# A change to a kernel

A Trainium2 kernel in raw Bass for eight cores. Each change is traced through the code before it is run; then its result is given, and at the end why.

## The inputs

From the reference program:

~~~python
D_MODEL = 1024
BATCH = 1
SEQ = 1024
DEPTH = 2
CHUNK = 64
N_EVEN = (DEPTH + 1) // 2
N_ODD = DEPTH // 2
D_FF = 4 * D_MODEL
RMS_EPS = 1e-6
RET_WIDTH = D_MODEL // 2
RET_HEADS = 4
RET_HEAD_DIM = RET_WIDTH // RET_HEADS
RET_ROPE_BASE = 10000.0
GN_EPS = 1e-5
POOL_WIDTH = D_MODEL - RET_WIDTH
POOL_WINDOWS = (2, 4, 8, 16)
POOL_GROUPS = len(POOL_WINDOWS)
POOL_GROUP_DIM = POOL_WIDTH // POOL_GROUPS
AB_IN_WIDTH = 4 * RET_WIDTH + POOL_WIDTH
AB_OUT_WIDTH = RET_WIDTH + POOL_WIDTH
ATT_HEADS = 16
ATT_HEAD_DIM = D_MODEL // ATT_HEADS
LEFT_CHUNKS = 8
BAND = (LEFT_CHUNKS + 1) * CHUNK
REL_CLIP = 128
N_REL = 2 * REL_CLIP + 1
NEG_INF = -1e30
kernel_name = "hybrid_retention_pool_chunkattn_trunk"
_drawn_inputs = setup_inputs
def setup_inputs(seed: int = 0) -> dict:
    key = jax.random.key(seed)
    ks = jax.random.split(key, 16)
    f32 = jnp.float32
    def nrm(k, shape, scale):
        return jax.random.normal(k, shape, f32) * scale
    return {
        "x": nrm(ks[0], (BATCH, SEQ, D_MODEL), 1.0),
        "mix_norm": 1.0 + nrm(ks[1], (DEPTH, D_MODEL), 0.05),
        "ffn_norm": 1.0 + nrm(ks[2], (DEPTH, D_MODEL), 0.05),
        "w_ffn_in": nrm(ks[3], (DEPTH, D_MODEL, D_FF), D_MODEL ** -0.5),
        "w_ffn_out": nrm(ks[4], (DEPTH, D_FF, D_MODEL), D_FF ** -0.5),
        "ab_w_in": nrm(ks[5], (N_EVEN, D_MODEL, AB_IN_WIDTH), D_MODEL ** -0.5),
        "ab_gn_gain": 1.0 + nrm(ks[6], (N_EVEN, RET_WIDTH), 0.05),
        "ab_w_pool": nrm(ks[7], (N_EVEN, POOL_GROUPS, POOL_GROUP_DIM, POOL_GROUP_DIM), POOL_GROUP_DIM ** -0.5),
        "ab_pool_scale": 1.0 + nrm(ks[8], (N_EVEN, POOL_WIDTH), 0.1),
        "ab_w_out": nrm(ks[9], (N_EVEN, AB_OUT_WIDTH, D_MODEL), AB_OUT_WIDTH ** -0.5),
        "c_w_qkv": nrm(ks[10], (N_ODD, D_MODEL, 3 * D_MODEL), D_MODEL ** -0.5),
        "c_rel_bias": nrm(ks[11], (N_ODD, ATT_HEADS, N_REL), 0.5),
        "c_w_out": nrm(ks[12], (N_ODD, D_MODEL, D_MODEL), D_MODEL ** -0.5),
        "final_norm": 1.0 + nrm(ks[13], (D_MODEL,), 0.05),
    }
def setup_inputs(seed=0):
    import zlib
    import numpy as np
    out = dict(_drawn_inputs(seed))
    spreads = {}
    factors = {'ab_gn_gain': 2.897, 'c_rel_bias': 2.669}
    for name, (base, spread) in spreads.items():
        noise = np.random.default_rng([zlib.crc32(name.encode()), seed]).standard_normal(out[name].shape)
        drawn = base * np.exp(spread * noise) if base else spread * noise
        out[name] = __import__('jax').numpy.asarray(drawn.astype(out[name].dtype))
    for name, factor in factors.items():
        out[name] = (out[name] * factor).astype(out[name].dtype)
    return out
~~~

## The kernel

This version passes the check below. Parts that the changes do not touch are left out, as marked.

~~~python
from contextlib import ExitStack
import concourse.bass as bass
from concourse import mybir
CORES = 8
P = 128
D = 1024
S = 1024
KT = D // P
OWN = S // CORES
CHUNK = 64
BACK = 8 * CHUNK
WIN = BACK + OWN
PRE = S - WIN
WB, PB = WIN // P, PRE // P
HW = WIN // 2
BANK = 512
# ... lines 17 to 19 left out
HALO = max(POOL_WINDOWS)
EDGE = max(POOL_WINDOWS)
FB = 4
# ... lines 23 to 25 left out
    (j, half) for half in (0, 1) for j in (KT // 2 - 2, KT // 2 - 1)]
RMS_EPS = 1e-6
# ... lines 28 to 31 left out
KB = PB + WB - 1
# ... lines 33 to 42 left out
U_BACK1 = U_IN1 + KT * FB
N_UNITS = U_BACK1 + KT * FB
RAW, SPARE, IN_X, IN_G, ONCE = 4, 2, 4, 2, 4
# ... lines 46 to 48 left out
PARTS = ((0, BANK), (BANK, BANK // 2), (BANK + BANK // 2, BANK // 2))
LAST_PARTS = ((0,), (1, 2))
Y_CUT = 384
# ... lines 52 to 63 left out
MINUS = ("M6", "M7", "M4")
# ... lines 65 to 76 left out
T_PS = T_GN + RET_HEADS
# ... lines 78 to 85 left out
class Chain:
    def __init__(self, eng, sem):
        self.eng, self.sem, self.k = eng, sem, 0
    def link(self, ins):
        ins.then_inc(self.sem, 1)
        self.k += 1
        self.eng.wait_ge(self.sem, self.k)
def is_up(u):
    return U_MLP0 <= u < U_K1 and (u - U_MLP0) // KT % 2 == 0
def whole(n):
    return sum(not is_up(u) for u in range(n))
def places(first, more, skip_up=False):
    free, made, taken, products = [(i, None, N_UNITS) for i in range(first)], first, [], []
    for u in range(N_UNITS):
# ... lines 100 to 108 left out
        free = [(made + i, None, times) for i, times in enumerate(new)] + free
        made += len(new)
        place, before, times = free.pop(0)
# ... lines 112 to 116 left out
SPLIT, HALF_SPLIT = places(SLOTS, {U_IN_G_SLOTS: IN_G_SLOTS * [2], U_KEYS_SLOT: [N_UNITS],
# ... lines 118 to 122 left out
def trunk(nc, weights, x_in, gains_in, small, rot, decay, w_pool, bias_in, gain_in, out):
    with ExitStack() as ctx:
        def sb(name, shape, dt=F32):
            return ctx.enter_context(nc.sbuf_tensor(name, shape, dt))
        def sem(name):
            return ctx.enter_context(nc.semaphore(name))
# ... lines 129 to 144 left out
        T = sb("T", [P, T_ALL])
        gains = sb("gains", [P, 4 * KT])
        warm = sb("warm", [P, P])
        eps = sb("eps", [P, 2])
        spare = sb("spare", [P, D])
        WP, sum5 = spare[:, 0:GROUPS * P], spare[:, D - BANK:D]
# ... lines 151 to 153 left out
        KD = sb("KD", [P, RET_HEADS * KB])
        v_sum = sb("v_sum", [P, (PB + WB) * RET_HEADS])
        row = sb("row", [P, 4 * 2 * PAIRS])
        stat = sb("stat", [P, 8])
        gn_stat = sb("gn_stat", [P, 3 * WB + 1])
        fin = sb("fin", [P, 8])
        m_at = place()
        M = sb("M", [P, 13952])
        PS = ctx.enter_context(nc.psum_tensor("PS", [P, 8, BANK], F32))
        PSf = PS[:, :, :].rearrange("p b n -> p (b n)")
        def m(at, n):
            return M[:, at:at + n]
# ... lines 166 to 174 left out
        state = [a_lo(f"state{h}", k, WB * P) for h, k in enumerate((5, 2, 6, 7))]
# ... lines 176 to 193 left out
        V1 = alias("V1", [P, WB, D], F32, a_at)
        ks_at = a_at + 4 * WB * D
        K_s = [[alias(f"K_s{i}{a}", [P, WIN], F32R, ks_at + 4 * WIN * (2 * i + a)) for a in (0, 1)] for i in (0, 1)]
        K_lo = [alias(f"K_lo{a}", [P, WIN], F32R, ks_at + 4 * WIN * (4 + a)) for a in (0, 1)]
        XT = m(0, D)
        Q_s = [alias(f"Q_s{a}", [P, PAIRS, P], F32R, m_at + 4 * (1024 + D * a)) for a in (0, 1)]
        Q_tok = m(3072, D)
# ... lines 201 to 207 left out
        gain_row = m(8704, D)
        K_in = m(9728, WIN)
        bias = [m(10368 + WIN * i, WIN) for i in range(4)] + [Xf[:, D * IN_X:D * IN_X + WIN]]
        NBIAS = len(bias)
# ... lines 212 to 215 left out
        Y = m(10752, D)
        XG = m(11776, D)
        XS = [m(9728 + BANK * i, BANK) for i in (0, 1)]
        H_hi = alias("H_hi", [P, KT * FB, P], F32R, g_at)
        H_lo = alias("H_lo", [P, KT * FB, P], F32R, g_at + 4 * KT * FB * P)
        more = [[alias(f"more{i}{lo}", [P, D], F32R, a_at + 4 * D * at) for lo, at in enumerate(pair)]
                for i, pair in enumerate(((WB, WB + 1), (0, 1), (2, 3), (WB + 2, WB + 3), (4, WB + 4)))]
        in_g_hi = alias("in_g_hi", [P, IN_G_SLOTS, D], F32R, g_at)
        in_g_lo = alias("in_g_lo", [P, IN_G_SLOTS, D], F32R, g_at + 4 * IN_G_SLOTS * D)
        in_g = alias("in_g", [P, ONCE + IN_G, D], F32, g_at + 8 * IN_G_SLOTS * D)
        def landed_at(u):
# ... lines 227 to 230 left out
            if n < SPARE:
                return (spare[:, :], m(12928, D))[n]
            n -= SPARE
            if n < IN_X:
                return Xf[:, D * n:D * (n + 1)]
# ... lines 236 to 238 left out
        def product_w(x, lo):
            at = BANK * (HALF_SPLIT[x][0] % 2)
            return (W_hi, W_lo)[lo][:, HALF_SPLIT[x][0] // 2, at:at + BANK]
# ... lines 242 to 253 left out
        def up_ps(j, of):
            return PS[:, up_bank(j, of), 0:HW]
        def w_part(u, lo):
            n = SPLIT[u][0]
            if n < SLOTS:
                return (W_hi, W_lo)[lo][:, n, :]
            n -= SLOTS
            if n < IN_G_SLOTS:
                return (in_g_hi, in_g_lo)[lo][:, n, :]
            return more[n - IN_G_SLOTS][lo][:, :]
        raw_landed = [sem(f"raw_landed{i}") for i in range(RAW + SPARE + IN_X + IN_G + ONCE)]
        w_hi, w_lo, unit_done, unit_read = sem("w_hi"), sem("w_lo"), sem("unit_done"), sem("unit_read")
        x_landed = [sem(f"x_landed{i}") for i in range(KT)]
        xp_landed = [sem(f"xp_landed{i}") for i in range(KT)]
        x_again = [sem(f"x_again{i}") for i in (0, 1)]
# ... lines 269 to 274 stand in the diff
        spread_done, r_ready = sem("spread_done"), sem("r_ready")
        v_done, v_read = sem("v_done"), sem("v_read")
        k_rot, k_turned, k_decayed = sem("k_rot"), sem("k_turned"), sem("k_decayed")
        state_done, state_ready = sem("state_done"), sem("state_ready")
        q_rot, q_decayed, gate_sg = sem("q_rot"), sem("q_decayed"), sem("gate_sg")
        score_done, p_ready, pv_done = sem("score_done"), sem("p_ready"), sem("pv_done")
        o_squared, gn_sd = sem("o_squared"), sem("gn_sd")
        gn_inv, o_scaled, ret_turned, gn_done = sem("gn_inv"), sem("o_scaled"), sem("ret_turned"), sem("gn_done")
        head_hi, head_ready = sem("head_hi"), sem("head_ready")
        pooled, mix_done, pool_hi, pool_ready = sem("pooled"), sem("mix_done"), sem("pool_hi"), sem("pool_ready")
# ... lines 285 to 293 left out
        xt_added, xt_sq, xt_sd, xt_inv, xg_ready = (
            sem("xt_added"), sem("xt_sq"), sem("xt_sd"), sem("xt_inv"), sem("xg_ready"))
# ... lines 296 to 305 left out
        gain_landed, out_landed = sem("gain_landed"), sem("out_landed")
        y_ready = [sem("y_ready0"), sem("y_ready1")]
# ... lines 308 to 311 left out
        def window_of(c):
            return PS[:, pair_of(c):pair_of(c) + 2, 0:HW]
# ... lines 314 to 316 left out
        def o_ps(g):
            return PS[:, 7, P:2 * P] if g < PAIRS - 2 else PS[:, 3, 0:P]
        SHARE_PS = PS[:, 5, HW:HW + P]
        def turned_at(k):
            return PS[:, (2, 3, 6, 7)[k % 4], P * (k // 4):P * (k // 4 + 1)]
        PT_PS = PSf[:, 6 * BANK:6 * BANK + WIN]
        @block.sync
        def _(sp):
            def unit(u):
                place, before = LAND[u]
                if before is not None and is_up(before):
                    fb, n = divmod(before - U_MLP0, 2 * KT)
                    sp.wait_ge(up_ready, PRODUCTS * fb + AT[n // 2, ("M3", "M4")[n % 2]] + 1)
                elif before is not None:
                    sp.wait_ge(w_lo, whole(before + 1))
                elif u >= U_IN_G:
                    sp.wait_ge(unit_done, whole(U_OUT1))
                elif u >= U_IN_X:
                    sp.wait_ge(xt_copied, 2)
                elif u >= U_SPARE:
                    sp.wait_ge(r_ready, 3)
                sp.dma_start(landed_at(u), weights[u]).then_inc(raw_landed[place], 16)
            for k in range(KT):
                if k == 0:
                    sp.dma_start(raw[:, 0, 0:BANK], weights[0, :, 0:BANK]).then_inc(first_landed, 16)
                sp.dma_start(XP[:, k, :], x_in[k, :, 0:PRE]).then_inc(xp_landed[k], 16)
                sp.dma_start(X[:, k, :], x_in[k, :, PRE:S]).then_inc(x_landed[k], 16)
                if k == 0:
                    sp.dma_start(raw[:, 0, BANK:D], weights[0, :, BANK:D]).then_inc(raw_landed[0], 16)
                elif k % 2 == 0:
# ... lines 347 to 355 stand in the diff
            pool.wait_ge(x_landed[KT - 1], 16)
            pool.dma_start(T[:, :], small).then_inc(const_landed, 16)
            pool.dma_start(M[:, 0:2 * S], rot).then_inc(rot_landed, 16)
            pool.dma_start(WP, w_pool).then_inc(wp_landed, 16)
            pool.dma_start(dec, decay).then_inc(dec_landed, 16)
            pool.wait_ge(pv_done, WB * RET_HEADS)
            for k in range(KT):
                pool.dma_start(X[:, k, :], x_in[k, :, PRE:S]).then_inc(x_again[k // 4], 16)
            pool.wait_ge(r_ready, 3)
            for n in range(2 * PAIRS):
# ... lines 366 to 369 left out
                pool.dma_start(bias[n % NBIAS], bias_in[n]).then_inc(bias_landed[n % NBIAS], 16)
# ... lines 371 to 373 left out
        def _(pe):
            def passes(u, hi, lo):
                return (w_part(u, 0), hi), (w_part(u, 0), lo), (w_part(u, 1), hi)
            def col_unit(u, c, hi, lo, first=HALO, width=HW, order=range(KT), ready=None, before={}, prior=False):
                pe.wait_ge(w_lo, whole(u + 1))
# ... lines 379 to 382 left out
                for n, k in enumerate(order):
                    if n in before:
                        before[n]()
                    if ready is not None:
                        pe.wait_ge(*ready(k))
                    for i, (w, x) in enumerate(passes(u, hi, lo)):
                        for half in (0, 1):
                            last = pe.matmul(PS[:, pair_of(c) + half, 0:width], w[:, P * k:P * (k + 1)],
                                             x[:, k, first + width * half:first + width * (half + 1)],
                                             start=(n == 0 and i == 0), stop=(n == KT - 1 and i == 2))
                        if prior:
                            x = Gp_hi if x is hi else Gp_lo
# ... lines 395 to 402 stand in the diff
            def spread(at, cols):
                for b in range(cols.shape[1]):
                    last = pe.transpose(PSf[:, at + P * b:at + P * (b + 1)], cols[:, b:b + 1].to_broadcast([P, P]), ident)
                return last
            def norm_sums(v, blocks, bank=6):
                pe.wait_ge(ss_added, KT * (v + 1))
                for b in range(blocks):
                    at = bank * BANK + P * b
                    last = pe.transpose(PSf[:, at:at + P], (SS2 if v == 2 else R)[:, P * b:P * (b + 1)], ident)
                last.then_inc(stat_done, 1)
            def norm_spread(v, blocks, bank=6):
                pe.wait_ge(inv_ready, v + 1)
                spread(bank * BANK, R_tok[:, 0:blocks]).then_inc(spread_done, 1)
            def wide(to, w, x):
                for c in range(0, WIN, BANK):
                    n = min(BANK, WIN - c)
                    last = pe.matmul(PSf[:, to * BANK + c:to * BANK + c + n], w, x[:, c:c + n], start=True, stop=True)
# ... lines 420 to 428 left out
            def states(h):
                pe.wait_ge(k_decayed, h + 1)
                for b in range(KB):
                    at = 6 * BANK + P * max(0, b - PB + 1)
                    last = pe.matmul(PSf[:, at:at + P], k_tok[:, P * b:P * (b + 1)], V0[b][:, P * h:P * (h + 1)],
# ... lines 434 to 467 left out
            for _ in range(WARM_UP):
                pe.matmul(PS[:, 7, 0:P], warm[:, :], warm[:, :], start=True, stop=True)
            for j in range(KT // 2):
                u = U_V0 + j
                if j:
                    pe.wait_ge(w_lo, whole(u + 1))
                end = j == KT // 2 - 1
                for b, kk in [(b, kk) for b in range(PB + WB) for kk in (0, 1)] if end else [
                        (b, kk) for kk in (0, 1) for b in range(PB + WB)]:
                    k = 2 * j + kk
                    if j == 0 and b == 0:
                        pe.wait_ge(*((w_lo, 1) if kk else (first_lo, 1)))
                    pe.wait_ge(gp_ready if b < PB else g_ready, k + 1)
                    if b < PB:
                        hi, lo = (x[:, k, P * b:P * (b + 1)] for x in (Gp_hi, Gp_lo))
                    else:
                        at = HALO + P * (b - PB)
                        hi, lo = (x[:, k, at:at + P] for x in (G_hi, G_lo))
                    last = row_tile(PS[:, b, :], u, kk, hi, lo, start=(k == 0), stop=(k == KT - 1))
                    if end and kk == 1 and b < PB + WB - 1:
                        last.then_inc(v_done, 1)
                last.then_inc(unit_done, 1)
# ... lines 490 to 502 left out
            for h in range(RET_HEADS):
# ... lines 504 to 510 left out
                col_unit(u + 2, c + 2, G_hi, G_lo, first=0, width=HWIN // 2,
# ... lines 512 to 514 left out
            for n in range(KT):
                col_unit(U_OUT0 + n, C_OUT0 + n, A_hi, A_lo, first=0, order=(0, 1, 2, 4, 5, 6, 3, 7),
                         ready=mixed if n == 0 else None, before={4: lambda: pool_product(GROUPS - 1)} if n == 0 else {})
            t1, t2 = slice(HALO, HALO + HW), slice(HALO + HW, HWIN)
            def product(fb, j, name, bank, start, of, ready=None):
                x = PRODUCTS * fb + AT[j, name]
                pe.wait_ge(up_ready, x + 1)
                for m in range(PAIRS_FB):
                    if ready is not None and fb == 0 and j == 0:
                        pe.wait_ge(ready, m + 1)
                    hi, lo = of(m)
                    for i, (w, b) in enumerate(((0, hi), (0, lo), (1, hi))):
                        last = pe.matmul(up_ps(j, bank), product_w(x, w)[:, P * m:P * (m + 1)], b,
                                         start=start and m == 0 and i == 0, stop=(m == PAIRS_FB - 1 and i == 2),
                                         skip_group_check=True)
# ... lines 530 to 581 left out
            def turn_queries(half):
                pe.wait_ge(q1_read, half + 1)
                for g in range(PAIRS // 2):
                    at = BANK * half + P * g
# ... lines 586 to 593 left out
            for u, half, j in V1_UNITS:
                pe.wait_ge(w_lo, whole(u + 1))
                for b in range(WB):
# ... lines 597 to 603 left out
                    for kk in (0, 1):
                        k, at = 2 * j + kk, HALO + P * b
# ... lines 606 to 609 left out
                last.then_inc(unit_done, 1)
                pe.wait_ge(w_lo, whole(u + 2))
                if j == 0 and half == 0:
                    pe.wait_ge(r_ready, 3)
                for kk in (0, 1):
                    k, at = 2 * j + kk, HALO + BACK
                    last = row_tile(PS[:, 6 + half, :], u + 1, kk, G_hi[:, k, at:at + P], G_lo[:, k, at:at + P],
                                    start=(k == 0), stop=(k == KT - 1))
                last.then_inc(unit_done, 1)
# ... lines 619 to 622 left out
            def key_tiles(g, ks):
                u = U_K1B + g - 1
                for k in ks:
                    if k == 0:
                        pe.wait_ge(w_lo, whole(u + 1))
# ... lines 628 to 636 left out
                if KT - 1 in ks:
                    last.then_inc(unit_done, 1)
            def out_tile(j, half, kk):
                u, k = U_OUT1 + OUT1.index((j, half)), 2 * j + kk
                pe.wait_ge(w_lo, whole(u + 1))
# ... lines 642 to 644 left out
                last = row_tile(PS[:, half, :], u, kk, AT_hi[:, k, :], AT_lo[:, k, :], start=(k == 0), stop=(k == KT - 1))
                if kk:
                    last.then_inc(unit_done, 1)
# ... lines 648 to 656 left out
            def scores1(g, a):
# ... lines 658 to 667 left out
                banks = [(PS[:, 2 + 2 * a + half, 0:HW], slice(HW * half, HW * (half + 1))) for half in (0, 1)]
                for to, cols in banks:
                    pe.matmul(to, Q_s[a][:, g, :], K_s[g % 2][a][:, cols], start=True, stop=False)
                for to, cols in banks:
                    last = pe.matmul(to, Q_s[a][:, g, :], K_lo[a][:, cols], start=False, stop=True)
# ... lines 673 to 685 left out
            def attend(g):
# ... lines 687 to 691 left out
                for b in range(WB):
                    for a in (0, 1):
                        n, own = 2 * g + a, slice(DH * a, DH * (a + 1))
# ... lines 695 to 730 left out
            def turn_residual(half):
                pe.wait_ge(xt_added, half + 1)
                for k in range(KT // 2 * half, KT // 2 * (half + 1)):
                    pe.transpose(turned_at(k), XT[:, P * k:P * (k + 1)], ident).then_inc(n_turned, 1)
            def turn_hidden(j):
# ... lines 736 to 738 left out
                for g in range(4):
                    last = pe.transpose(PS[:, 6 + j % 2, P * g:P * (g + 1)], h_sq[j % 2][:, P * g:P * (g + 1)], ident)
                last.then_inc(h_turned, 1)
            turn_residual(0)
            for n, (j, p) in enumerate(IN1):
# ... lines 744 to 746 left out
                pe.wait_ge(w_lo, whole(u + 1))
# ... lines 748 to 751 left out
                for kk in (0, 1):
                    k = 2 * p + kk
                    if j == 0:
                        pe.wait_ge(n_ready, k + 1)
                    last = row_tile(PS[:, 4 + j % 2, :], u, kk, N_hi[:, k, :], N_lo[:, k, :],
                                    start=(k == 0), stop=(k == KT - 1))
                last.then_inc(unit_done, 1)
            for half in (0, 1):
                for p in range(KT * FB // 2):
                    u = U_BACK1 + KT * FB // 2 * half + p
# ... lines 762 to 773 stand in the diff
            link = Chain(act, act_step).link
            def slot_free(before):
                if isinstance(before, tuple):
                    act.wait_ge(up_done, before[1] + 1)
                else:
                    act.wait_ge(unit_done, whole(before + 1))
            def split_product(x):
                j, name = ORDER[x % PRODUCTS]
                fb = x // PRODUCTS
                (u1, u2), pair = up_units(fb, j), PAIRS_FB * fb + j
# ... lines 784 to 790 left out
                act.activation(blocks4(product_w(x, 0)), product_raw(fb, j, name), ACT.Copy,
                               scale=-1.0 if name in MINUS else 1.0).then_inc(up_hi, 1)
            def split(u):
                if u >= N_UNITS:
# ... lines 795 to 803 left out
                elif u >= U_IN_G_SLOTS:
                    act.wait_ge(unit_done, whole(U_OUT1))
                act.copy(w_part(u, 0), landed_at(u)).then_inc(w_hi, 1)
# ... lines 807 to 810 left out
            def norm_root(v, blocks):
                act.wait_ge(ss_ready, v + 1)
                act.activation(sd_tok[:, 0:blocks], ss_tok[:, 0:blocks], ACT.Sqrt, bias=eps[:, 0:1],
                               scale=1.0 / D).then_inc(sd_ready, 1)
# ... lines 815 to 821 left out
            act.activation(stat[:, 5:6], eps[:, 0:1], ACT.Square)
            act.wait_ge(gains_landed, 16)
            for k in range(KT):
                act.wait_ge(xp_landed[k], 16)
                act.activation(Gp_hi[:, k, :], XP[:, k, :], ACT.Copy, scale=gained(0, k)).then_inc(gp_hi, 1)
                act.activation(G_hi[:, k, 0:HALO], XP[:, k, PRE - HALO:PRE], ACT.Copy, scale=gained(0, k))
                act.wait_ge(x_landed[k], 16)
                act.activation(G_hi[:, k, HALO:HWIN], X[:, k, :], ACT.Copy, scale=gained(0, k)).then_inc(g_hi, 1)
# ... lines 830 to 837 left out
            def decay_keys(h):
# ... lines 839 to 843 left out
                for b in range(KB):
                    at = 6 * BANK + P * b
                    last = act.activation(k_tok[:, P * b:P * (b + 1)], PSf[:, at:at + P], ACT.Copy,
                                          scale=KD[:, KB * h + b:KB * h + b + 1])
# ... lines 848 to 858 left out
            def pool_split(i):
                act.wait_ge(mix_done, i + 1)
                act.activation(A_hi[:, RET_HEADS + i, :], PSf[:, 6 * BANK:6 * BANK + WIN], ACT.Copy,
                               scale=T[:, T_PS + i:T_PS + i + 1]).then_inc(pool_hi, 1)
            for h in range(RET_HEADS):
# ... lines 864 to 875 left out
                act.activation(gn_stat[:, 3 * WB:], eps[:, 1:2], ACT.Sqrt)
# ... lines 877 to 883 left out
                act.activation(gn_stat[:, WB:2 * WB], gn_stat[:, 0:WB], ACT.Sqrt, bias=eps[:, 1:2],
                               scale=1.0 / P).then_inc(gn_sd, 1)
# ... lines 886 to 894 left out
            for k in range(KT):
# ... lines 896 to 900 left out
                if k % 2 == 0:
                    act.activation(G_hi[:, k, HALO:HALO + HW], X[:, k, 0:HW], ACT.Copy, scale=g).then_inc(first_hi, 1)
                    act.wait_ge(diff_made, m + 1)
                    act.activation(G_hi[:, k, HALO + HW:HWIN], diff, ACT.Copy, scale=g).then_inc(first_hi, 1)
                    if m:
                        act.wait_ge(t_made, 3 * m)
                    act.activation(diff_g, diff, ACT.Copy, scale=g).then_inc(diff_scaled, 1)
                else:
                    act.activation(b22_g, X[:, k, HW:WIN], ACT.Copy, scale=g).then_inc(b22_scaled, 1)
                    for i in range(3):
                        act.wait_ge(t_made, 3 * m + i + 1)
                        act.copy(T_hi[:, i, m, :], t_sum[i]).then_inc(t_hi, 1)
                        if i == 0:
                            act.activation(G_hi[:, k, HALO:HWIN], X[:, k, :], ACT.Copy, scale=g).then_inc(b2_hi, 1)
# ... lines 915 to 927 left out
            for fb in range(FB):
                for i, (j, name) in enumerate(ORDER):
# ... lines 930 to 941 left out
                    if name == "M4":
                        act.activation(c2[j % 2][:, 0:HW], up_ps(j, 0), ACT.Relu, scale=-1.0).then_inc(c21_made, 1)
# ... lines 944 to 963 left out
                for k in range(KT):
                    ahead(u, k)
                    if fb == FB - 1:
                        act.wait_ge(x_made, k + 1)
                        act.activation(G_hi[:, k, HALO:HWIN], X[:, k, :], ACT.Copy, scale=gained(2, k)).then_inc(g_hi, 1)
# ... lines 969 to 972 left out
            def copy_queries(half):
                act.wait_ge(q1_turned, half + 1)
                for a in (0, 1):
                    own = slice(DH * a, DH * (a + 1))
                    last = act.copy(Q_s[a][own, 4 * half:4 * half + 4, :].rearrange("p g n -> p (g n)"),
                                    PS[own, 6 + half, :])
                last.then_inc(qs_hi, 1)
            def copy_own(half):
                act.wait_ge(x_turned, half + 1)
                act.copy(XT[:, BANK * half:BANK * (half + 1)], PS[:, 6 + half, :]).then_inc(xt_copied, 1)
            def keys_hi(g):
# ... lines 984 to 986 left out
                for a in (0, 1):
                    own = slice(DH * a, DH * (a + 1))
# ... lines 989 to 991 left out
            for u, half, j in V1_UNITS:
# ... lines 993 to 995 left out
                if j == KT // 2 - 1:
                    for b in range(WB):
                        if b < WB - 1:
                            act.wait_ge(v1_done, (WB - 1) * half + b + 1)
                        else:
                            act.wait_ge(unit_done, whole(u + 1))
                        act.activation(V1[:, b, BANK * half:BANK * (half + 1)], PS[:, value_bank(half, b), :], ACT.Copy,
                                       scale=R_tok[:, b:b + 1]).then_inc(v1_read, 1)
# ... lines 1004 to 1008 left out
            def exp(n):
                act.wait_ge(negm_ready, n + 1)
                act.activation(prob[n % 4], prob[n % 4], ACT.Exp, scale=-1.0, bias=row[:, n:n + 1],
# ... lines 1012 to 1061 left out
            def last_square(i):
                first, n = PARTS[i]
                act.wait_ge(xt_added, 3 + i)
                act.activation(Y[:, first:first + n], XT[:, first:first + n], ACT.Square,
                               accum_out=fin[:, i:i + 1]).then_inc(xt_sq, 1)
            def residual_square(half):
                act.wait_ge(xt_added, half + 1)
                act.activation(XS[half], XT[:, BANK * half:BANK * (half + 1)], ACT.Square,
                               accum_out=stat[:, half:half + 1]).then_inc(xt_sq, 1)
            split(U_IN1 + 3)
            for k in range(KT):
# ... lines 1073 to 1075 left out
                act.activation(N_hi[:, k, :], turned_at(k), ACT.Copy, scale=gained(3, k)).then_inc(n_hi, 1)
            for i in range(5, AHEAD):
                split(U_IN1 + i)
            def hidden_hi(j):
                act.wait_ge(h_turned, j + 1)
                act.wait_ge(w_lo, whole(U_IN_G + IN_G + ONCE))
                act.wait_ge(unit_done, whole(U_IN_G_SLOTS + 2 * IN_G_SLOTS + SLOTS))
                act.copy(H_hi[:, 4 * j:4 * j + 4, :].rearrange("p g n -> p (g n)"), PS[:, 6 + j % 2, :]).then_inc(h_hi, 1)
            def hidden_square(j):
                act.wait_ge(unit_done, whole(U_IN1 + IN1_END[j] + 1))
                if j >= 2:
                    act.wait_ge(h_turned, j - 1)
                act.activation(h_relu[j % 2], PS[:, 4 + j % 2, :], ACT.Relu).then_inc(h_relued, 1)
                act.wait_ge(h_relued, j + 1)
                act.activation(h_sq[j % 2], h_relu[j % 2], ACT.Square).then_inc(h_squared, 1)
            for n in range(2 * KT * FB):
                if n - 1 in IN1_END:
                    hidden_square(IN1_END.index(n - 1))
                split(U_IN1 + n + AHEAD)
                if n - HIDDEN_HI in IN1_END:
                    hidden_hi(IN1_END.index(n - HIDDEN_HI))
                if n == KT * FB + 6:
                    residual_square(0)
                    residual_square(1)
                if n == 2 * KT * FB - 6:
                    last_square(0)
                    act.activation(fin[:, 6:7], eps[:, 0:1], ACT.Sqrt)
# ... lines 1103 to 1112 stand in the diff
            def split(u):
                if u >= N_UNITS:
                    return
                dve.wait_ge(w_hi, whole(u + 1) - 1)
                dve.tensor_tensor(w_part(u, 1), landed_at(u), w_part(u, 0).bitcast(F32), ALU.subtract).then_inc(w_lo, 1)
            def low(to, of, gain, hi):
                return dve.scalar_tensor_tensor(out=to, in0=of, scalar=gain, in1=hi.bitcast(F32), op0=ALU.mult,
                                                op1=ALU.subtract)
            def gained(v, k):
                return gains[:, KT * v + k:KT * v + k + 1]
            def add_squares(v, k, width):
# ... lines 1124 to 1127 left out
                else:
                    dve.wait_ge(ss_added, KT * v + k)
                    dve.tensor_tensor(total, total, of, ALU.add).then_inc(ss_added, 1)
            def token_sums(v, blocks, bank=6):
                dve.wait_ge(stat_done, v + 1)
                dve.tensor_reduce(ss_tok[:, 0:blocks], PSf[:, bank * BANK:bank * BANK + P * blocks].rearrange(
                    "p (b n) -> p b n", b=blocks), AX.X, ALU.add).then_inc(ss_ready, 1)
# ... lines 1135 to 1140 left out
            dve.memset(eps[:, 0:1], RMS_EPS)
            dve.memset(eps[:, 1:2], GN_EPS).then_inc(const_set, 1)
            def split_first(half, landed, ready):
                cols = slice(BANK * half, BANK * (half + 1))
                dve.wait_ge(landed, 16)
                link(dve.tensor_copy(w_part(0, 0)[:, cols], landed_at(0)[:, cols]))
                dve.tensor_tensor(w_part(0, 1)[:, cols], landed_at(0)[:, cols], w_part(0, 0)[:, cols].bitcast(F32),
# ... lines 1148 to 1166 left out
            for b in range(PB + WB):
                if b < PB + WB - 1:
                    dve.wait_ge(v_done, b + 1)
                else:
                    dve.wait_ge(unit_done, whole(U_K0))
                total = v_sum[:, RET_HEADS * b:RET_HEADS * (b + 1)]
                link(dve.tensor_reduce(total, by_head(PS[:, b, :]), AX.X, ALU.add))
                dve.scalar_tensor_tensor(out=by_head(V0[b]),
                                         in0=total.rearrange("p (h o) -> p h o", o=1).to_broadcast([P, RET_HEADS, P]),
                                         scalar=-1.0 / P, in1=by_head(PS[:, b, :]), op0=ALU.mult,
                                         op1=ALU.add).then_inc(v_read, 1)
# ... lines 1178 to 1183 left out
            dve.tensor_tensor(KD[:, :].rearrange(by_block, b=KB), T[:, T_KD:T_KD + RET_HEADS * KB].rearrange(by_block, b=KB),
                              R_tok[:, 0:KB].rearrange("p (o b) -> p o b", o=1).to_broadcast([P, RET_HEADS, KB]), ALU.mult)
            dve.wait_ge(rot_landed, 16)
            dve.tensor_tensor(cos, cos, R[:, :], ALU.mult)
            link(dve.tensor_tensor(sin, sin, R[:, :], ALU.mult))
            win, pre = slice(PRE, S), slice(0, PRE)
            def rotate_keys(h):
                c = C_K0 + h
                dve.wait_ge(unit_done, whole(U_K0 + h + 1))
# ... lines 1193 to 1195 left out
                ps, ps_pre = window_of(c), PS[:, 4 + c % 2, 0:PRE]
                dve.tensor_tensor(halves(kT[h]), ps, halves(cos[:, win]), ALU.mult)
                dve.tensor_tensor(kp, ps_pre, cos[:, pre], ALU.mult)
                for to, of in ((slice(0, 64), slice(64, P)), (slice(64, P), slice(0, 64))):
                    dve.tensor_tensor(TR[to, pre], ps_pre[of], sin[to, pre], ALU.mult)
                    last = dve.tensor_tensor(halves(TR[to, win]), ps[of], halves(sin[to, win]), ALU.mult)
                last.then_inc(unit_read, 1)
                dve.wait_ge(unit_read, c + 1)
                dve.tensor_tensor(kp, kp, TR[:, pre], ALU.add)
                dve.tensor_tensor(kT[h], kT[h], TR[:, win], ALU.add).then_inc(k_rot, 1)
            def carry_state(h):
                block_decay = (1.0 - 2.0 ** (-5 - h)) ** P
                dve.wait_ge(state_done, h + 1)
                last = dve.tensor_copy(state[h][:, 0:P], PS[:, 6, 0:P])
                for b in range(1, WB):
                    link(last)
                    last = dve.scalar_tensor_tensor(out=state[h][:, P * b:P * (b + 1)], in0=state[h][:, P * (b - 1):P * b],
                                                    scalar=block_decay, in1=PSf[:, 6 * BANK + P * b:6 * BANK + P * (b + 1)],
                                                    op0=ALU.mult, op1=ALU.add)
# ... lines 1215 to 1222 left out
            def rotate_query(h):
                c = C_HEAD + 3 * h
                dve.wait_ge(unit_done, whole(U_HEAD + 3 * h + 1))
# ... lines 1226 to 1230 left out
                dve.tensor_tensor(halves(qT), ps, halves(cos[:, win]), ALU.mult)
                for to, of in ((slice(0, 64), slice(64, P)), (slice(64, P), slice(0, 64))):
                    last = dve.tensor_tensor(halves(TR[to, win]), ps[of], halves(sin[to, win]), ALU.mult)
                last.then_inc(unit_read, 1)
                dve.wait_ge(unit_read, c + 1)
                dve.tensor_tensor(qT, qT, TR[:, win], ALU.add).then_inc(q_rot, 1)
# ... lines 1237 to 1239 left out
                dve.tensor_tensor(blocks(q_dec), blocks(qT), from_start.to_broadcast([P, WB, P]),
                                  ALU.mult).then_inc(q_decayed, 1)
# ... lines 1242 to 1245 left out
            def pool_window(i):
                c, w = C_HEAD + 3 * i + 2, POOL_WINDOWS[i]
                dve.wait_ge(unit_done, whole(U_HEAD + 3 * i + 3))
# ... lines 1249 to 1252 left out
                while lag < w:
                    nxt, at = summed[step % 2], 2 * lag - 1
                    ins = dve.tensor_tensor(nxt[:, at:HWIN], cur[:, at:HWIN], cur[:, at - lag:HWIN - lag], ALU.add)
# ... lines 1256 to 1272 left out
            for h in range(RET_HEADS):
# ... lines 1274 to 1283 left out
                dve.wait_ge(unit_done, whole(u + 2))
                if h:
                    dve.wait_ge(head_hi, h)
                dve.tensor_tensor(halves(gate), window_of(c + 1), halves(R[:, win]), ALU.mult).then_inc(unit_read, 1)
                dve.wait_ge(score_done, h + 1)
                for b in range(WB):
                    cols = slice(P * b, P * (b + 1))
                    dve.scalar_tensor_tensor(out=probs[:, cols], in0=PSf[:, 4 * BANK + P * b:4 * BANK + P * (b + 1)],
                                             scalar=R_tok[:, PB + b:PB + b + 1], in1=dec[:, 2 * P * h:P * (2 * h + 1)],
                                             op0=ALU.mult, op1=ALU.mult).then_inc(p_ready, 1)
# ... lines 1294 to 1302 left out
                dve.tensor_tensor(blocks(O), blocks(PSf[:, 6 * BANK:6 * BANK + WIN]), inverse.to_broadcast([P, WB, P]),
                                  ALU.mult).then_inc(o_scaled, 1)
                dve.wait_ge(ret_turned, h + 1)
                dve.scalar_tensor_tensor(out=O, in0=PSf[:, 4 * BANK:4 * BANK + WIN], scalar=T[:, T_GN + h:T_GN + h + 1],
                                         in1=gate, op0=ALU.mult, op1=ALU.mult).then_inc(gn_done, 1)
# ... lines 1308 to 1310 left out
            def split_product(x):
# ... lines 1312 to 1316 left out
                def put_sum(to, a, b):
                    dve.tensor_tensor(of(to), a, b, ALU.add).then_inc(up_sum, 1)
# ... lines 1319 to 1323 left out
                hi, lo = blocks4(product_w(x, 0)).bitcast(F32), blocks4(product_w(x, 1))
# ... lines 1325 to 1327 left out
                else:
                    dve.tensor_tensor(lo, of(name), hi, ALU.subtract).then_inc(up_ready, 1)
# ... lines 1330 to 1343 left out
            def sum_inputs(k):
# ... lines 1345 to 1356 left out
                dve.scalar_tensor_tensor(out=t_sum[0], in0=right, scalar=g, in1=diff_g, op0=ALU.mult,
                                         op1=ALU.add).then_inc(t_made, 1)
                dve.wait_ge(b22_scaled, m + 1)
                dve.scalar_tensor_tensor(out=t_sum[1], in0=X[:, k - 1, HW:WIN], scalar=gained(1, k - 1), in1=b22_g,
                                         op0=ALU.mult, op1=ALU.subtract).then_inc(t_made, 1)
# ... lines 1362 to 1372 left out
            for k in range(KT):
# ... lines 1374 to 1377 left out
                dve.wait_ge(unit_done, whole(U_OUT0 + k + 1))
                dve.tensor_tensor(halves(X[:, k, :]), halves(X[:, k, :]), window_of(C_OUT0 + k),
                                  ALU.add).then_inc(unit_read, 1)
# ... lines 1381 to 1389 left out
            for fb in range(FB):
                for i, (j, name) in enumerate(ORDER):
# ... lines 1392 to 1396 left out
                    if name == "M2":
                        dve.wait_ge(q_kept, pair + 1)
                        dve.tensor_tensor(c11, c11, up_ps(j, 1), ALU.add).then_inc(q_read, 1)
                        if j:
                            tile_lo(fb, 2 * j - 2)
                    if name == "M3":
                        dve.wait_ge(u_kept, pair + 1)
                        dve.tensor_tensor(c12, c12, up_ps(j, 2), ALU.add).then_inc(c12_made, 1)
                        if j:
                            tile_lo(fb, 2 * j - 1)
                    if name == "M7":
                        dve.wait_ge(r_kept, pair + 1)
                        dve.tensor_tensor(c22, c22, up_ps(j, 0), ALU.add).then_inc(c22_made, 1)
# ... lines 1410 to 1423 left out
                for k in range(KT):
# ... lines 1425 to 1427 left out
                    dve.wait_ge(unit_done, whole(u + k + 1))
                    dve.tensor_tensor(halves(scaled[k % 2]), window_of(c + k), halves(R[:, 0:WIN]),
                                      ALU.mult).then_inc(unit_read, 1)
                    dve.wait_ge(unit_read, c + k + 1)
                    last = dve.tensor_tensor(X[:, k, :], X[:, k, :], scaled[k % 2], ALU.add)
                    if fb == FB - 1:
# ... lines 1434 to 1438 left out
            def keys_in(g):
                dve.wait_ge(unit_done, whole((U_K1 if g == 0 else U_K1B + g - 1) + 1))
                if g:
                    dve.wait_ge(k1_ready, g)
                dve.tensor_tensor(halves(K_in), PS[:, 0:2, 0:HW], halves(R[:, 0:WIN]), ALU.mult).then_inc(unit_read, 1)
            def keys_split(g):
                dve.wait_ge(k1_hi, g + 1)
                dve.wait_ge(unit_read, C_K1 + g + 1)
                for a in (0, 1):
                    own, other = slice(DH * a, DH * (a + 1)), slice(DH * (1 - a), DH * (2 - a))
# ... lines 1449 to 1451 left out
                for a in (0, 1):
                    own = slice(DH * a, DH * (a + 1))
# ... lines 1454 to 1456 left out
            def queries_lo(half):
                dve.wait_ge(qs_hi, half + 1)
                for a in (0, 1):
                    own, other = slice(DH * a, DH * (a + 1)), slice(DH * (1 - a), DH * (2 - a))
                    pairs = slice(4 * half, 4 * half + 4)
                    last = dve.tensor_tensor(Q_s[a][other, pairs, :].rearrange("p g n -> p (g n)"), PS[own, 6 + half, :],
# ... lines 1463 to 1469 left out
            for u, half, j in V1_UNITS:
# ... lines 1471 to 1476 left out
                if j == KT // 2 - 1:
                    dve.wait_ge(unit_done, whole(u + 2))
                    dve.tensor_scalar(Q_tok[:, BANK * half:BANK * (half + 1)], PS[:, 6 + half, :], R_tok[:, WB - 1:WB],
                                      DH ** -0.5, ALU.mult, ALU.mult).then_inc(q1_read, 1)
            def biased(n):
# ... lines 1482 to 1484 left out
                dve.tensor_tensor_reduce(halves(prob[n % 4]), PS[:, 2 + 2 * a:4 + 2 * a, 0:HW], halves(bias[n % NBIAS]), -1.0,
                                         3.0e38, ALU.add, ALU.min, row[:, n:n + 1]).then_inc(negm_ready, 1)
            def output(g):
                dve.wait_ge(o_done, g + 1)
                dve.wait_ge(share_kept, g + 1)
                dve.tensor_tensor(O_pair[g % 2], o_ps(g), share_of[g % 2], ALU.mult).then_inc(o_ready, 1)
            def share(g):
                dve.wait_ge(exp_done, 2 * g + 2)
                part = row[:, 32 + 2 * g:34 + 2 * g]
                link(dve.reciprocal(part, row[:, 16 + 2 * g:18 + 2 * g]))
                dve.tensor_copy(share_cols.rearrange("p (a n) -> p a n", a=2),
                                part.rearrange("p (a o) -> p a o", o=1).to_broadcast([P, 2, DH])).then_inc(share_ready, 1)
# ... lines 1497 to 1527 left out
                else:
                    split(U_OUT1 + {5: 2, 6: 5, 7: 8}[g])
                output(g)
                if PAIRS - 3 <= g < PAIRS - 1:
                    split(U_OUT1 + {5: 3, 6: 6}[g])
                if g == PAIRS - 2:
                    outputs_lo(g)
            outputs_lo(PAIRS - 1)
            def residual(half):
                cols = slice(BANK * half, BANK * (half + 1))
# ... lines 1538 to 1549 stand in the diff
                    dve.wait_ge(xt_added, 3 + i)
                    last = dve.tensor_tensor(XG[:, first:first + n], XT[:, first:first + n], gain_row[:, first:first + n],
                                             ALU.mult)
                last.then_inc(xg_ready, 1)
            split(U_IN1 + 1)
            residual(0)
            for k in range(KT):
                if k == KT // 2:
                    residual(1)
                    split(U_IN1 + 2)
# ... lines 1560 to 1564 left out
            def hidden_lo(j):
                dve.wait_ge(h_hi, j + 1)
                dve.tensor_tensor(H_lo[:, 4 * j:4 * j + 4, :].rearrange("p g n -> p (g n)"), PS[:, 6 + j % 2, :],
                                  H_hi[:, 4 * j:4 * j + 4, :].rearrange("p g n -> p (g n)").bitcast(F32),
                                  ALU.subtract).then_inc(h_ready, 1)
            for n in range(2 * KT * FB):
                split(U_IN1 + n + AHEAD)
                if n - HIDDEN_HI in IN1_END:
                    hidden_lo(IN1_END.index(n - HIDDEN_HI))
                if n == KT * FB + 8:
                    dve.wait_ge(xt_sq, 2)
                    link(dve.tensor_tensor(stat[:, 2:3], stat[:, 0:1], stat[:, 1:2], ALU.add))
                    link(dve.tensor_scalar(stat[:, 2:3], stat[:, 2:3], 1.0 / D, RMS_EPS, ALU.mult, ALU.add))
                    link(dve.reciprocal(stat[:, 6:7], stat[:, 2:3]))
# ... lines 1579 to 1587 stand in the diff
            dve.wait_ge(xg_ready, 2)
            dve.tensor_scalar(Y[:, Y_CUT:D], XG[:, Y_CUT:D], fin[:, 5:6], None, ALU.mult).then_inc(y_ready[1], 1)
def _col(w):
    return list(w.reshape(KT, P, -1, P).transpose(2, 1, 0, 3).reshape(-1, P, D))
def _rows(w, half):
    return list(w[:, BANK * half:BANK * (half + 1)].reshape(-1, 2, P, BANK).transpose(0, 2, 1, 3).reshape(-1, P, D))
def _shape_tables():
    import numpy as np
    f = np.float32
# ... lines 1597 to 1618 left out
def kernel(x, mix_norm, ffn_norm, w_ffn_in, w_ffn_out, ab_w_in, ab_gn_gain, ab_w_pool, ab_pool_scale, ab_w_out,
# ... lines 1620 to 1631 left out
    def part(i, n):
        return w_in[:, i * ret + n * P:i * ret + (n + 1) * P]
    units = _rows(w_in[:, 2 * ret:3 * ret], 0)
    for h in range(RET_HEADS):
        units += _col(part(1, h)[:, turned])
    for h in range(RET_HEADS):
        units += _col(part(0, h)[:, turned]) + _col(part(3, h)) + _col(part(4, groups[h]))
    made = [*range(RET_HEADS), *(RET_HEADS + groups)]
    units += _col(ab_w_out[0].reshape(KT, P, D)[made].reshape(D, D))
    for fb in range(FB):
        cols = slice(fb * D, (fb + 1) * D)
        units += _col(w_ffn_in[0][:, cols]) + _col(w_ffn_out[0][cols])
    keys = _col(w_qkv[:, D:2 * D])
    units += keys[:1]
    for half in (0, 1):
        for v, q in zip(_rows(w_qkv[:, 2 * D:], half), _rows(w_qkv[:, :D], half)):
# ... lines 1648 to 1651 left out
    hidden = [_rows(w_ffn_in[1], j) for j in range(2 * FB)]
    units += [hidden[j][p] for j, p in IN1]
    for half in (0, 1):
        units += _rows(w_ffn_out[1], half)
    weights = np.stack(units)
    assert len(weights) == N_UNITS
# ... lines 1658 to 1663 left out
    padded = np.concatenate([np.zeros((S - OWN, D), np.float32), x[0]])
    shared = {
# ... lines 1666 to 1669 left out
        "gain_in": np.broadcast_to(final_norm, (P, D)),
# ... lines 1671 to 1673 left out
    for core in range(CORES):
# ... lines 1675 to 1689 left out
    out = nc.dram_tensor("out", (OWN, D), F32, kind="ExternalOutput").ap()
# ... lines 1691 to 1693 left out
~~~

## The check

Each version is built for the chip and then run in the instruction-level simulator with its race detector on. The run must end, and the outputs must be finite and agree with the reference within bounds. A version can fail by a data race, a semaphore race, a deadlock, NaN or inf, wrong values, a read of memory that it has not written, or a refusal by the build. The simulator fills memory that was never written with NaN and refuses most reads of bytes that still belong to an earlier tile.

## Change 1, to the kernel above

~~~diff
--- before.py
+++ after.py
@@ -269,6 +269,7 @@
         const_landed, const_set, rot_landed = sem("const_landed"), sem("const_set"), sem("rot_landed")
         gains_landed, first_landed, first_lo = sem("gains_landed"), sem("first_landed"), sem("first_lo")
         gp_hi, gp_ready = sem("gp_hi"), sem("gp_ready")
+        part_done = sem("part_done")
         dec_landed, wp_landed = sem("dec_landed"), sem("wp_landed")
         g_hi, g_ready, sq_ready, ss_added = sem("g_hi"), sem("g_ready"), sem("sq_ready"), sem("ss_added")
         stat_done, ss_ready, sd_ready, inv_ready = sem("stat_done"), sem("ss_ready"), sem("sd_ready"), sem("inv_ready")
@@ -347,9 +348,8 @@
                     unit(k // 2)
             for u in range(KT // 2, N_UNITS):
                 unit(u)
-            for half, cols in enumerate((slice(0, Y_CUT), slice(Y_CUT, D))):
-                sp.wait_ge(y_ready[half], 1)
-                sp.dma_start(out[:, cols], Y[:, cols]).then_inc(out_landed, 16)
+            sp.wait_ge(y_ready[1], 1)
+            sp.dma_start(out[:, Y_CUT:D], Y[:, Y_CUT:D]).then_inc(out_landed, 16)
             sp.wait_ge(out_landed, 32)
         @block.gpsimd
         def _(pool):
@@ -395,8 +395,9 @@
                             last = pe.matmul(PS[:, 4 + c % 2, 0:PRE], w[:, P * k:P * (k + 1)], x[:, k, :],
                                              start=(n == 0 and i == 0), stop=(n == KT - 1 and i == 2))
                 last.then_inc(unit_done, 1)
-            def row_tile(to, u, kk, hi, lo, start, stop):
-                cols = slice(BANK * kk, BANK * (kk + 1))
+            def row_tile(to, u, kk, hi, lo, start, stop, part=(0, BANK)):
+                first, n = part
+                cols = slice(BANK * kk + first, BANK * kk + first + n)
                 for i, (x, w) in enumerate(((hi, 0), (lo, 0), (hi, 1))):
                     last = pe.matmul(to, x, w_part(u, w)[:, cols], start=start and i == 0, stop=stop and i == 2)
                 return last
@@ -762,12 +763,20 @@
                     pe.wait_ge(w_lo, whole(u + 1))
                     if half == 0 and p == HIDDEN_TURN - 1:
                         turn_hidden(2 * FB - 1)
+                    if u == N_UNITS - 1:
+                        for i in LAST_PARTS[1]:
+                            for kk in (0, 1):
+                                k, (first, n) = 2 * p + kk, PARTS[i]
+                                last = row_tile(PS[:, 1 + i, 0:n], u, kk, H_hi[:, k, :], H_lo[:, k, :],
+                                                start=(kk == 0), stop=(kk == 1), part=(first - BANK, n))
+                            last.then_inc(part_done, 1)
+                        break
                     for kk in (0, 1):
                         k = 2 * p + kk
                         if half == 0:
                             pe.wait_ge(h_ready, k // 4 + 1)
                         last = row_tile(PS[:, half, :], u, kk, H_hi[:, k, :], H_lo[:, k, :],
-                                        start=(k == 0), stop=(k == KT * FB - 1))
+                                        start=(k == 0), stop=(k == KT * FB - 1 - 2 * half))
                     last.then_inc(unit_done, 1)
         @block.scalar
         def _(act):
@@ -1103,10 +1112,13 @@
             for i in LAST_PARTS[1]:
                 last_square(i)
             act.wait_ge(xt_sd, 1)
-            act.activation(fin[:, 4:5], fin[:, 3:4], ACT.Sqrt, bias=eps[:, 0:1], scale=1.0 / D).then_inc(xt_sd, 1)
+            act.wait_ge(xt_sq, 2 + len(PARTS))
+            act.activation(fin[:, 4:5], fin[:, 2:3], ACT.Sqrt, bias=fin[:, 3:4], scale=1.0 / D).then_inc(xt_sd, 1)
             act.wait_ge(xt_inv, 1)
             act.wait_ge(xg_ready, 1)
             act.activation(Y[:, 0:Y_CUT], XG[:, 0:Y_CUT], ACT.Copy, scale=fin[:, 5:6]).then_inc(y_ready[0], 1)
+            act.wait_ge(y_ready[0], 1)
+            act.dma_start(out[:, 0:Y_CUT], Y[:, 0:Y_CUT]).then_inc(out_landed, 16)
         @block.vector
         def _(dve):
             link = Chain(dve, dve_step).link
@@ -1538,12 +1550,21 @@
                 dve.wait_ge(unit_done, whole(U_OUT1 + OUT1.index((KT // 2 - 1, half)) + 1))
                 dve.tensor_tensor(XT[:, cols], XT[:, cols], PS[:, half, :], ALU.add).then_inc(xt_added, 1)
             def residual_last(half):
-                dve.wait_ge(unit_done, whole(U_BACK1 + KT * FB // 2 * (half + 1)))
+                dve.wait_ge(unit_done, whole(U_BACK1 + KT * FB // 2 * (half + 1) - half))
+                if half:
+                    link(dve.scalar_tensor_tensor(out=XT[:, BANK:D], in0=PS[:, 1, :], scalar=stat[:, 6:7],
+                                                  in1=XT[:, BANK:D], op0=ALU.mult, op1=ALU.add))
                 for i in LAST_PARTS[half]:
                     first, n = PARTS[i]
-                    at = first - BANK * half
-                    dve.scalar_tensor_tensor(out=XT[:, first:first + n], in0=PS[:, half, at:at + n], scalar=stat[:, 6:7],
-                                             in1=XT[:, first:first + n], op0=ALU.mult, op1=ALU.add).then_inc(xt_added, 1)
+                    if half:
+                        dve.wait_ge(part_done, i)
+                    dve.scalar_tensor_tensor(out=XT[:, first:first + n], in0=PS[:, 1 + i if half else 0, 0:n],
+                                             scalar=stat[:, 6:7], in1=XT[:, first:first + n], op0=ALU.mult,
+                                             op1=ALU.add).then_inc(xt_added, 1)
+                if half:
+                    dve.wait_ge(xt_sq, 4)
+                    link(dve.tensor_tensor(fin[:, 3:4], fin[:, 0:1], fin[:, 1:2], ALU.add))
+                    dve.tensor_scalar(fin[:, 3:4], fin[:, 3:4], 1.0 / D, RMS_EPS, ALU.mult, ALU.add).then_inc(xt_sd, 1)
                 dve.wait_ge(gain_landed, 16)
                 for i in LAST_PARTS[half]:
                     first, n = PARTS[i]
@@ -1579,9 +1600,6 @@
                 if n == 2 * KT * FB - 10:
                     residual_last(0)
             residual_last(1)
-            dve.wait_ge(xt_sq, 2 + len(PARTS))
-            dve.scalar_tensor_tensor(out=fin[:, 3:4], in0=fin[:, 0:1], scalar=fin[:, 1:2], in1=fin[:, 2:3], op0=ALU.add,
-                                     op1=ALU.add).then_inc(xt_sd, 1)
             dve.wait_ge(xt_sd, 2)
             dve.reciprocal(fin[:, 5:6], fin[:, 4:5]).then_inc(xt_inv, 1)
             dve.wait_ge(xt_inv, 1)
~~~

### Trace

1. The diff in order.
 - Hunk 1 adds semaphore `part_done`.
 - Hunk 2: the sync queue stores only `Y[:, 384:1024]`, after `y_ready[1]`; its wait for `out_landed` 32 stays.
 - Hunk 3: `row_tile` takes a column part, default (0, 512).
 - Hunk 4: the last unit goes to `PS[:, 1 + i, 0:n]`, banks 2 and 3, with `part_done` instead of `unit_done`; the stop index of half 1 moves.
 - Hunk 5: the final Sqrt reads `fin[:, 2:3]` with bias `fin[:, 3:4]`, and the scalar queue stores `Y[:, 0:384]`.
 - Hunk 6: `residual_last(1)` folds bank 1 first, then the parts, then forms `fin[:, 3:4]`.
 - Hunk 7 removes the old sum and its wait for `xt_sq` 5.

2. Output stores. Scalar writes `Y[:, 0:384]`, increments `y_ready[0]`, waits for it, then issues its DMA. Sync waits `y_ready[1]`, incremented by Vector's write of `Y[:, 384:1024]`. Can `out_landed` reach 32 without both? Each store adds 16 in all, so 32 needs both full increments. No wait for 16 exists, so no intermediate value is read. The column ranges of `out` are disjoint. The Trainium skill's "DMA: Bandwidth & Descriptors" says a plain DMA may be issued from SP or ACT. Closed.

3. `row_tile`. With the default part, `cols` is 512*kk to 512*kk+512, as before. For the last unit, `PARTS[1]` is (512, 256), giving part (0, 256): columns 0:256 for kk=0 and 512:768 for kk=1. `PARTS[2]` is (768, 256), giving part (256, 256): 256:512 and 768:1024. The destination is 256 fp32 wide each time. Shapes and output columns agree.

4. Loop on TensorE. `KT * FB // 2` is 16.
 - Half 0, p=0: k=0,1 into bank 0, start at k=0. At p=15, k=31 has stop (31 - 0).
 - Half 1, p=0: k=0 starts bank 1. A middle trip p=7 handles k=14,15. At p=14, k=28,29; stop is at 31 - 2 = 29. `unit_done` is incremented.
 - Half 1, p=15: u = N_UNITS - 1. k=30,31 go to bank 2 (i=1), then to bank 3 (i=2); each group starts at kk=0 and stops at kk=1. `part_done` becomes 1, then 2. The break leaves the inner loop on its last trip.
 The wait for `w_lo` still precedes. H for k=30,31 was already waited for in half 0 through `h_ready` 8. All 32 k contribute once to each column.

5. Are banks 2 and 3 free? Their last printed user is `turned_at(k)` (banks 2, 3, 6, 7), copied by Scalar as `N_hi`. TensorE waits `n_ready` up to 8 in the first hidden group. The increment of `n_ready` is in left-out Vector lines, but it gates the use of both `N_hi` and `N_lo`, both derived from those banks, so it follows the reads. Later printed traffic is banks 4 and 5 for hidden tiles, 6 and 7 for transposes, 0 and 1 for output. `start` clears bits only in its own bank, which is bank 2 or 3, never the partial sum in bank 1.

6. Does some wait still want the missing `unit_done`? The only printed one covering the last unit was `residual_last(1)`. It now waits for whole(U_BACK1 + 32 - 1) = whole(N_UNITS - 1), exactly the count reached after p=14. For half 0, whole(U_BACK1 + 16) is unchanged. Slot reuse waits name units whose slot a later unit takes, so the last unit cannot be one.

7. PSUM collisions. Vector's first operation reads bank 1 after p=14 while TensorE writes banks 2 and 3: different banks. The read of bank 2 waits `part_done` 1 while TensorE may write bank 3; the read of bank 3 waits 2. The expression `1 + i if half else 0` parses as (1+i) or 0, so half 0 reads bank 0, columns 0:512. No same-bank overlap. One PSUM input each, so the operand rule holds.

8. Residual chain on Vector. `XT[:, 512:1024]` is written by the bank-1 operation with `link`, which waits. Only then do the part operations read `XT` again: no stale read on the same engine. Were the earlier `XT` values visible? The write of `residual(1)` is `xt_added` 2, and `residual_last(0)` waits for 3. Scalar's `residual_square(1)` reads that half; Vector waits `xt_sq` 2 before forming `stat`. `xt_added` goes 3 (half 0), 4, 5, matching `last_square(i)` waiting 3+i.

9. `xt_sq`: 1 and 2 from `residual_square`, 3 from `last_square(0)`, 4 from part 1, 5 from part 2, all Scalar, in queue order. Vector's wait for 4 therefore means `fin[:, 0:1]` and `fin[:, 1:2]` are written. Could this deadlock? Vector has already issued both part operations, so `xt_added` 5 comes; Scalar needs only 4 for the awaited square. No cycle.

10. `fin[:, 3:4]` = (s0 + s1), linked, then times 1/1024 plus 1e-6, incrementing `xt_sd` to 1. Scalar waits `xt_sd` 1 and `xt_sq` 5, then computes sqrt(s2/1024 + fin3). That equals sqrt(total/1024 + eps); epsilon counted once. The bias is a [128, 1] fp32 SBUF operand, legal. Scalar raises `xt_sd` to 2 only after having seen 1, so neither wait is ambiguous.

11. The removed wait for `xt_sq` 5 on Vector also protected `Y[:, 384:1024]`, scratch of the squares: `last_square(2)` writes `Y[:, 768:1024]`. Is Vector's final write of that range now racing? Vector waits `xt_sd` 2, incremented by the Sqrt behind Scalar's own wait for `xt_sq` 5. So that square has completed before. Ordered through Scalar. Scalar's own rewrite of `Y[:, 0:384]` follows the same wait.

12. `XG` for half 1 waits `xt_added` 4 and 5, then `xg_ready` reaches 2; Scalar's copy of columns 0:384 needs only half 0, `xg_ready` 1. `xt_inv` is unchanged. One more semaphore is small growth; the total cannot be formed from the printed lines.

13. The riskiest access is Vector's write over `last_square(2)`'s scratch in `Y`. It is closed by Scalar's `act.wait_ge(xt_sq, 2 + len(PARTS))` before `xt_sd` becomes 2. Banks 2 and 3 come next, closed by `n_ready`. No step leaves a fault; the version is expected to pass.

Verdict before the run: it passes the check (chance of passing: 91 in 100).

### Result

The version passed the check. It also gave the right result on a Trainium2 chip.

## Why change 1 passed

A near version failed with a data race:

~~~text
PsumBankConflict: PSUM bank conflict (core 0): DVE READ(PS) and the earlier PE WRITE(PS) both use PSUM bank 1, partitions 0-31, and nothing orders them: the earlier instruction is PE instruction #5912 and engine DVE is only synchronized with PE instructions through #5906.
Prior Instruction I-7279 :  PE Matmult out=[dt.float32@PS_set+768:[[4096, 128], [1, 256]]] in=[dt.float32r@W_lo_set+2816:[[3072, 128], [1, 256]], dt.float32r@H_hi_74_set+3968:[[4096, 128], [1, 128]]] start_tensor_calc=False stop_tensor_calc=True tile_size=(128, 128) tile_position=(0, 0)  update:S[part_done]++1
[cut]
~~~

From that version to this one (the hunks that bear on the fault; 2 others are left out):

~~~diff
--- before.py
+++ after.py
@@ -778,5 +777,5 @@
                             pe.wait_ge(h_ready, k // 4 + 1)
                         last = row_tile(PS[:, half, :], u, kk, H_hi[:, k, :], H_lo[:, k, :],
-                                        start=(k == 0), stop=(k == KT * FB - 1), free=(half == 1))
+                                        start=(k == 0), stop=(k == KT * FB - 1 - 2 * half))
                     last.then_inc(unit_done, 1)
         @block.scalar
@@ -1552,13 +1551,15 @@
                 dve.tensor_tensor(XT[:, cols], XT[:, cols], PS[:, half, :], ALU.add).then_inc(xt_added, 1)
             def residual_last(half):
-                if half == 0:
-                    dve.wait_ge(unit_done, whole(U_BACK1 + KT * FB // 2))
+                dve.wait_ge(unit_done, whole(U_BACK1 + KT * FB // 2 * (half + 1) - half))
+                if half:
+                    link(dve.scalar_tensor_tensor(out=XT[:, BANK:D], in0=PS[:, 1, :], scalar=stat[:, 6:7],
+                                                  in1=XT[:, BANK:D], op0=ALU.mult, op1=ALU.add))
                 for i in LAST_PARTS[half]:
                     first, n = PARTS[i]
-                    at = first - BANK * half
                     if half:
                         dve.wait_ge(part_done, i)
-                    dve.scalar_tensor_tensor(out=XT[:, first:first + n], in0=PS[:, half, at:at + n], scalar=stat[:, 6:7],
-                                             in1=XT[:, first:first + n], op0=ALU.mult, op1=ALU.add).then_inc(xt_added, 1)
+                    dve.scalar_tensor_tensor(out=XT[:, first:first + n], in0=PS[:, 1 + i if half else 0, 0:n],
+                                             scalar=stat[:, 6:7], in1=XT[:, first:first + n], op0=ALU.mult,
+                                             op1=ALU.add).then_inc(xt_added, 1)
                 if half:
                     dve.wait_ge(xt_sq, 4)
~~~

The place most likely to break is the hand-over of the last unit's sums from TensorE to Vector in two parts. Vector reads the first part while TensorE may still write the second, so they must lie in different banks. `row_tile(PS[:, 1 + i, 0:n], ...)` puts them in banks 2 and 3, and Vector waits `part_done` 1 or 2 before each read. Bank 1 is read only after `- half` in the `unit_done` count, when its last writer, k = 29, is done.

The near version kept both parts in bank 1. The message shows PE instruction #5912 writing at `PS_set+768`, which is 512 + 256: bank 1, second half, with its `part_done` increment. Vector was ordered only through #5906. The six matmuls between are one part (two kk, three passes). The reader is likely the fold of columns 0:256 after `part_done` 1. Disjoint columns do not help: the message names the bank, and the Trainium skill's PSUM page gives the same rule per bank and 32-partition quadrant.

Separate banks also let the last parts use `start=(kk == 0)`. That page says such a flag clears the written bits of its own bank only. Bank 1's group closes at `KT * FB - 1 - 2 * half`, and the linked fold adds it to `XT` before the parts are added.

The trace in hindsight. The forecast was right. Step 7 decided it, with step 4's placement of k = 30 and 31 in banks 2 and 3. Step 5 rests partly on a left-out line: the increment of `n_ready` after the last reads of banks 2 and 3 is not printed. The pass leaves no conflict there in the simulator. Step 13 ranked the scratch in `Y` above the banks, while the near version failed at the banks. Step 12 left the semaphore total open; the build accepted it. The chip run was also right; no chip run of the near version is shown, so the case against a shared bank rests on the message and on the PSUM page.

To carry over. When a change lets Vector read part of a matmul result before the rest is finished, check that the part read and the part still being written lie in different PSUM banks (or quadrants), not merely in different columns, and that the wait covers the last write to the bank being read.
